# A change to a kernel

A Trainium2 kernel in raw Bass. Each change is traced through the code before it is run; then its result is given, and at the end why.

## The inputs

From the reference program:

~~~python
D_MODEL = 1024
BATCH = 1
SEQ = 512
DEPTH = 2
DEC_BATCH = 8
DEC_SEQ = 16
PAST_LEN = 512
CHUNK = 64
N_EVEN = (DEPTH + 1) // 2
N_ODD = DEPTH // 2
HEAD_DIM = 64
MIX_WIDTH = D_MODEL
FOX_WIDTH = MIX_WIDTH // 2
FOX_HEADS = FOX_WIDTH // HEAD_DIM
RW_WIDTH = MIX_WIDTH - FOX_WIDTH
RW_HEADS = RW_WIDTH // HEAD_DIM
W_LORA = 64
A_LORA = 64
G_LORA = 128
FOX_COLS = 3 * FOX_WIDTH + FOX_HEADS
RW_OFF_W = 3 * RW_WIDTH
RW_OFF_A = RW_OFF_W + W_LORA
RW_OFF_G = RW_OFF_A + A_LORA
RW_COLS = RW_OFF_G + G_LORA
EVEN_IN = FOX_COLS + RW_COLS
Q_BLOCK = 128
GM_CHUNK = 128
GM_GROUPS = 8
GM_WIDTH = D_MODEL
GM_GDIM = GM_WIDTH // GM_GROUPS
D_FF = 2816
FFN_RES_SCALE = 0.5
RMS_EPS = 1e-6
LN_EPS = 1e-5
GN_EPS = 64e-5
kernel_name = 'fox_rwkv7_gmlp_streaming_step'
~~~

The reference program's inputs, by name, type and shape:

~~~text
x_prompt: float32 [1, 512, 1024]
x_sample: float32 [8, 16, 1024]
cache_fox_k: float32 [1, 8, 512, 8, 64]
cache_fox_v: float32 [1, 8, 512, 8, 64]
cache_fox_logf: float32 [1, 8, 512, 8]
state_rwkv: float32 [1, 8, 8, 64, 64]
state_rwkv_shift: float32 [1, 8, 1, 1792]
norm_g: float32 [2, 6, 1024]
ffn_w_in: float32 [2, 2, 1024, 5632]
ffn_w_out: float32 [2, 2, 2816, 1024]
even_w_in: float32 [1, 1024, 3336]
fox_bf: float32 [1, 8]
rw_mu: float32 [1, 1792]
rw_w0: float32 [1, 512]
rw_w2: float32 [1, 64, 512]
rw_a0: float32 [1, 512]
rw_a2: float32 [1, 64, 512]
rw_g2: float32 [1, 128, 512]
rw_kk: float32 [1, 512]
rw_ka: float32 [1, 512]
rw_rk: float32 [1, 8, 64]
rw_ln_g: float32 [1, 512]
rw_ln_b: float32 [1, 512]
even_w_out: float32 [1, 1024, 1024]
gm_w_in: float32 [1, 1024, 2048]
gm_ln_g: float32 [1, 1024]
gm_ln_b: float32 [1, 1024]
gm_w_s: float32 [1, 8, 128, 128]
gm_b_s: float32 [1, 8, 128]
gm_w_out: float32 [1, 1024, 1024]
~~~

## The kernel

This version passes the check below. Parts that the changes do not touch are left out, as marked.

~~~python
import math
from contextlib import ExitStack
import concourse.bass as bass
from concourse import mybir
F32 = mybir.dt.float32
F32R = mybir.dt.float32r
ALU = mybir.AluOpType
ACT = mybir.ActivationFunctionType
AX = mybir.AxisListType.X
P = 128
D = 1024
KD = D // P
# ... lines 13 to 21 left out
FOXH, HEAD = 8, 64
# ... lines 23 to 27 left out
EVEN_BANKS = (4, 5, 6, 7, 0)
ODD_BANKS = (1, 2, 3, 4, 5)
# ... lines 30 to 38 left out
    at, out = 0, {}
# ... lines 40 to 44 left out
RW_DVE = {
# ... lines 46 to 53 left out
    "streams": """
        gk0 gk1 y_bonus-- y_gate-- tn2 qn2 lo-- tn3 qn3 yc- qn4 y0 u yt spread yc yn- y_bonus- y_gate- yn sadd0 s0 lo- y_bonus
        sadd1 s1 y_gate lo sadd2 s2 sadd3 s3 so1 so3
    """.split(),
}
RW_ACT = {
    "first": """
# ... lines 61 to 72 stand in the diff
RW_PE = {
    "first": """
# ... lines 75 to 98 stand in the diff
    at, n = {}, 0
    for body in range(-1, TT):
        for name in steps["first" if body < 0 else "prompt" if body < TT - 1 else "streams"]:
            if name[-1] != "-" or body >= name.count("-"):
                n += 1
                at[name.rstrip("+-"), body + name.count("+") - name.count("-")] = n
    return at
RWC = {"tril_p": P, "tril_s": P, "levels": 6 * HEAD, "two_heads": P, "eye": HEAD, "stream_rows": 4,
# ... lines 107 to 115 left out
def build(nc, io):
    ctx = ExitStack()
    with ctx:
# ... lines 119 to 138 left out
        with ExitStack() as unsplit:
            reset_p, reset_s, lt_odd, t9 = (unsplit.enter_context(nc.sbuf_tensor(n, [P, 512], F32))[:, :]
# ... lines 141 to 153 left out
        ident = sb("ident", [P, P])
# ... lines 155 to 172 left out
        with ExitStack() as even:
# ... lines 174 to 199 left out
            with ExitStack() as wkv:
# ... lines 201 to 203 left out
                lora_wa, lora_g = wb("lora_wa", [P, 512]), wb("lora_g", [P, 512])
                tanh_w, sig_g = wb("tanh_w", [P, P]), wb("sig_g", [P, P])
# ... lines 206 to 209 left out
                gate = [wb("gate0", [P, 512])]
# ... lines 211 to 213 left out
                bonus = [wb("bonus0", [P, 512]), wb("bonus1", [P, 512]), bonus2]
# ... lines 215 to 246 left out
        def level_mask(lv):
            return rwc["levels"][:, (lv - 1) * HEAD:lv * HEAD]
# ... lines 249 to 253 left out
        prompt_state = state[1]
        gB_even, gK = (norm_buf[:, D * i:D * i + D].rearrange("p (h c) -> p h c", h=8) for i in range(2))
        gB = [gB_even, gB_odd]
        q_inv, t_inv, y1, lt_even = (norm_buf[:, 512 * i:512 * i + 512] for i in range(4, 8))
        lt_m = [lt_even, lt_odd]
        b_tok, k_tok, v_tok, a_tok = (xn_buf[:, 512 * i:512 * i + 512] for i in range(4))
        raw0, raw1 = (pair_raw[i][:, :, :].rearrange("p k c -> p (k c)") for i in range(2))
        G, u_tok, bT, kT = raw0[:, 0:512], raw0[:, 512:1024], raw1[:, 0:512], raw1[:, 512:1024]
# ... lines 262 to 264 left out
        spread_u, spread_v = (rwflat[:, 4096 + 2048 * i:6144 + 2048 * i].rearrange("p (h s v) -> p h s v", h=8, s=4)
                              for i in range(2))
        ps = ctx.enter_context(nc.psum_tensor("ps", [P, 8, 512], F32))
# ... lines 268 to 306 left out
        s_rwd, s_rwa, s_rwe, s_rwp = (sem(f"rw_{n}_steps") for n in ("dve", "act", "pe", "pool"))
# ... lines 308 to 343 left out
        def sp_row(sp, i, base, half_base, src):
            if early(i, base) is not None:
                return
            last = i - 2 if early(i - 2, base) is None else i - 6
            sp.wait_ge(s_row_lo, base + last + 3)
# ... lines 349 to 440 left out
        def row_products(pe, kt, base, left_hi, left_lo, g, k, t):
            i, bank = g * kt + k, (ODD_BANKS if g % 2 else EVEN_BANKS)[t]
# ... lines 443 to 484 left out
        def splits_and_outputs(kt, groups, split, evict, last=True, first=0):
# ... lines 486 to 672 left out
        def act_ffn(act, f, m):
            before_m = FFN_NORM[f]
            for c in range(FF_CHUNKS):
                n0, r0, h0, g0 = ffn_counts(f"ffn{f}", c)
                p, k0, hb = SUMMED_FROM[c], summed_base(f, c), hid_base(f, c)
                def tile(j, m=None):
# ... lines 679 to 690 left out
                    else:
                        for dst, src in two_banks(flat_silu, 0, m):
                            ins = act.activation(dst, src, ACT.Silu)
                        ins.then_inc(s_pair_read[0], 1)
# ... lines 695 to 758 left out
        def dve_sums(dve, slot, q, raw):
            gate, up = raw_slot[slot]
            dve.wait_ge(s_wide_raw[slot][1], raw)
            dve.tensor_tensor(sums[:, 0, :, :], up[:, 0:4, :], up[:, 4:8, :], ALU.add).then_inc(s_sum, 1)
            dve.wait_ge(s_wide_raw[slot][0], raw)
            dve.wait_ge(s_sum, q * 4 + 1)
            dve.tensor_tensor(sums[:, 1, :, :], sums[:, 0, :, :], gate[:, 0:4, :], ALU.subtract).then_inc(s_sum, 1)
            dve.tensor_tensor(up[:, 0:4, :], gate[:, 0:4, :], up[:, 0:4, :], ALU.subtract).then_inc(s_sum, 1)
# ... lines 767 to 782 left out
        def dve_high_tokens(dve, f):
            raw = yflat.rearrange("p (k c) -> p k c", k=KD)
            dve.wait_ge(s_alo, 5 * FFN_NORM[f] + TT)
            for k in (0, 4):
                dve.tensor_tensor(raw[:, k:k + 4, :], act_hi[:, k:k + 4, :].bitcast(F32),
                                  act_lo[:, k:k + 4, :].bitcast(F32), ALU.add).then_inc(s_low_k if k == 0 else s_tsum, 1)
# ... lines 789 to 805 left out
        def dve_ffn(dve, f):
            for c in range(FF_CHUNKS):
# ... lines 808 to 810 left out
                def tile(j, m=None):
# ... lines 812 to 825 left out
                    else:
                        for (dst, src), (left, _) in zip(two_banks(flat_hid, 2, m), two_banks(flat_silu, 0, m)):
                            ins = dve.tensor_tensor(dst, left, src, ALU.mult)
                        ins.then_inc(s_pair_read[1], 1)
# ... lines 830 to 843 left out
                def summed_tile(j, n, q, slot, last, raw=None):
# ... lines 845 to 851 left out
                    dve.tensor_tensor(hid[:, 1, :], fifth[:, :], ps[:, B_BANK, 0:HALF], ALU.add).then_inc(s_joined, 1)
# ... lines 853 to 856 left out
                    dve.tensor_tensor(silu[:, 1, :], silu[:, 1, :], ps[:, E_BANK, 0:HALF], ALU.add).then_inc(s_joined, 1)
# ... lines 858 to 904 left out
                def evict(g, t):
                    wait_output(dve, g, t, FF_K, r0, g0)
                    bank = (ODD_BANKS if g % 2 else EVEN_BANKS)[t]
                    dst = y[:, t, g * 512:(g + 1) * 512]
                    if c == 0:
                        dve.tensor_copy(dst, ps[:, bank, :]).then_inc(s_evict, 1)
                    else:
                        dve.wait_ge(s_evict, g0 * TT + 1)
                        dve.tensor_tensor(dst, dst, ps[:, bank, :], ALU.add).then_inc(s_evict, 1)
# ... lines 914 to 1010 left out
        def dve_norm(dve, m, scale, evict):
            dve.wait_ge(s_sq[0], 10 * (m - 1) + TT)
            dve.tensor_scalar(stat[:, 7, :], stat[:, 0, :], 1 / D / scale ** 2, RMS_EPS / scale ** 2,
                              ALU.mult, ALU.add).then_inc(s_bias, 1)
            dve.wait_ge(s_gpost, 16 * m)
            for s in range(TT):
# ... lines 1017 to 1032 left out
                dve.scalar_tensor_tensor(out=x[:, s, :], in0=y[:, s, :], scalar=stat[:, 2, s:s + 1],
                                         in1=x[:, s, :], op0=ALU.mult, op1=ALU.add).then_inc(s_xnew, 1)
# ... lines 1035 to 1072 left out
        def sp_even_in(sp):
# ... lines 1074 to 1076 left out
            sp.dma_start(bf_all[:, :], io["fox_bf"].broadcast_to([P, FOXH])).then_inc(s_f_raw, 16)
# ... lines 1078 to 1095 left out
            for k in range(KD):
# ... lines 1097 to 1101 left out
                if 2 <= k < 6:
                    pair = slice(2 * SEQ * (k - 2), 2 * SEQ * (k - 1))
                    sp.dma_start(norm_buf[:, pair], c8_memory[:, pair].broadcast_to([P, 2 * SEQ])).then_inc(s_cr, 16)
        def pe_even_in(pe):
# ... lines 1106 to 1109 left out
            pe.transpose(ps[:, 5, 128:240], shift_rows[:, :], ident[0:112, 0:112]).then_inc(s_par, 1)
# ... lines 1111 to 1164 left out
        def act_even_in(act):
# ... lines 1166 to 1168 left out
            def tile(n, dst, last, scale=1.0):
# ... lines 1170 to 1172 left out
                if n is n0:
                    for to, src in two_banks(dst, 0, 1):
                        ins = act.activation(to, src, ACT.Copy, scale=scale)
                    ins.then_inc(s_pair_read[0], 1)
# ... lines 1177 to 1221 left out
        def dve_even_in(dve):
# ... lines 1223 to 1226 left out
            def tile(n, dst, last, scale=None):
# ... lines 1228 to 1230 left out
                if n is n0:
                    for to, src in two_banks(dst, 2, 1):
                        ins = dve.tensor_scalar(to, src, scale, None, ALU.mult)
                    ins.then_inc(s_pair_read[1], 1)
# ... lines 1235 to 1247 left out
            dve.tensor_tensor(logf[:, :, :], ps[:, 4, 0:TT * FOXH].rearrange("p (t h) -> p t h", h=FOXH),
                              bf_all[:, :].rearrange("p (o h) -> p o h", o=1).broadcast_to([P, TT, FOXH]),
                              ALU.add).then_inc(s_z, 1)
            for c in range(2):
                ins = dve.memset(prev[c][:, 0:1], 0.0)
            ins.then_inc(s_mu0, 1)
# ... lines 1254 to 1266 left out
            for j in range(NRW):
# ... lines 1268 to 1278 left out
                for c in range(2):
# ... lines 1280 to 1284 left out
                    dve.scalar_tensor_tensor(out=halves(rw, i), in0=wide(2 * c), scalar=mu_rest[:, i:i + 1],
                                             in1=prev[c][:, 0:TOK].rearrange("p (a b) -> p a b", a=2),
                                             op0=ALU.mult, op1=ALU.add).then_inc(s_pair_read[c], 1)
# ... lines 1288 to 1355 left out
        def dve_prompt(dve):
# ... lines 1357 to 1367 left out
            def inverse(n):
# ... lines 1369 to 1379 left out
            def turned(n):
                p, qt, kl, b = pstep(n)
                dve.wait_ge(s_pt, 2 * n + 2)
                if n >= 2:
                    dve.wait_ge(s_o, n - 1)
                dve.tensor_copy(prob_t[n % 2][1][:, 0:kl], ps[:, 5, 0:kl]).then_inc(s_ptd, 1)
# ... lines 1386 to 1405 left out
        def pool_prompt(pool):
            def mask(n):
# ... lines 1408 to 1411 left out
                pool.tensor_tensor(block, block, causal.rearrange("p (o c) -> p o c", o=1).broadcast_to([P, 2, P]),
                                   ALU.add).then_inc(s_mask, 1)
# ... lines 1414 to 1493 left out
        def pe_streams(pe, step):
# ... lines 1495 to 1518 left out
            def scores(b):
# ... lines 1520 to 1528 left out
                pe.matmul(ps[:, 5, 0:P], sel_all[:, b, :], c_all[:, SEQ:TOK], start=False, stop=False,
                          skip_group_check=True)
                pe.matmul(ps[:, 5, 0:P], ident[:, :], new_mask[:, b, :], start=False, stop=True,
                          skip_group_check=True).then_inc(s_sc2, 1)
# ... lines 1533 to 1550 left out
            def turn_out(b):
                pe.wait_ge(s_on2, b + 1)
                pe.transpose(ps[:, 7, P:2 * P], out2, ident[:, :]).then_inc(s_ot2, 1)
# ... lines 1554 to 1579 left out
        def act_streams(act, step):
# ... lines 1581 to 1591 left out
            def turned(b):
                act.wait_ge(s_pt2, b + 1)
                if b:
                    act.wait_ge(s_o2, b)
                act.activation(prob_t2[:, :], flat[:, 6 * 512:6 * 512 + TOK], ACT.Copy).then_inc(s_ptr2, 1)
# ... lines 1597 to 1619 left out
        def dve_streams(dve, step):
# ... lines 1621 to 1641 left out
            def outputs(b):
                dve.wait_ge(s_oh2, b + 1)
                for h in range(2):
                    ins = dve.tensor_tensor(diagonal(act_lo, h, b), products(h), diagonal(act_hi, h, b).bitcast(F32),
                                            ALU.subtract)
                ins.then_inc(s_ol2, 1)
# ... lines 1648 to 1687 left out
        def pool_streams(pool):
# ... lines 1689 to 1699 left out
            pool.tensor_copy(logf_all[:, :].rearrange("p (b h) -> p b h", b=2 * NSEQ),
                             logf[:, 4:5, :].broadcast_to([P, 2 * NSEQ, FOXH]))
            pool.tensor_copy(k_new, qk[:, 4:8, SEQ:TOK]).then_inc(s_qkn, 1)
        F4 = lambda a: a.rearrange("p (k c) -> p k c", k=4)
        H8 = lambda a: a.rearrange("p (h c) -> p h c", h=8)
        def stretch(v, n, c):
            return v.rearrange("p (k o) -> p k o", o=1).broadcast_to([P, n, c])
        def same(v, n):
            return v.rearrange("p (o c) -> p o c", o=1).broadcast_to([P, n, v.shape[-1]])
        def head(j, h):
# ... lines 1710 to 1715 stand in the diff
            return rw[:, a:b, columns_of(X)]
        def chunked(a, n):
            return a.rearrange("p k (n c) -> p k n c", n=n)
        def centred(X):
            return (t6, t7) if X == LAST else (yc, ysq)
        def decays(X):
            return (t2_streams, NSEQ) if X == TT - 1 else (t2_prompt, 2)
        def each_head():
            return [(j, h, 4 * h + j) for j in range(4) for h in range(2)]
        V, A, E, L = (step_counts(steps) for steps in (RW_DVE, RW_ACT, RW_PE, RW_POOL))
        def stepper(signal, steps, body):
            names = iter([n for n in steps[body if isinstance(body, str) else "prompt"]
                          if n[-1] != "-" or isinstance(body, str) or body >= n.count("-")])
            def step(ins, name):
                assert next(names) == name, name
                ins.then_inc(signal, 1)
# ... lines 1732 to 1734 left out
        def sp_rwkv_loads(sp):
# ... lines 1736 to 1739 left out
            sp.dma_start(lora_wa[0:64, :], io["rw_w2"][0]).then_inc(s_rwc, 16)
            sp.dma_start(lora_wa[64:128, :], io["rw_a2"][0]).then_inc(s_rwc, 16)
            sp.dma_start(lora_g[:, :], io["rw_g2"][0]).then_inc(s_rwc, 16)
# ... lines 1743 to 1746 left out
        def sp_rwkv(sp):
# ... lines 1748 to 1754 left out
            sp.wait_ge(s_rwe, E["ts3", -1])
            sp_early_rows(sp, r0, range(2, 6), even_out_row)
            sp.wait_ge(s_rwa, A["prompt_state", LAST])
            for h in range(2):
                sp.dma_start(io["rs_p"][0, 0].rearrange("(p h) v k -> h v p k", h=2)[h],
                             prompt_state[part(h), :].rearrange("p (j k) -> p j k", j=4)).then_inc(s_rsp, 16)
# ... lines 1761 to 1763 left out
            sp.wait_ge(s_rwe, E["su0", LAST])
# ... lines 1765 to 1783 left out
        def act_sigmoid(act, X, step, i):
            act.wait_ge(s_rwe, E["lora_wa", X])
            for j in range(4):
                n = 4 * i + j
                ins = act.activation(F4((t0, t5)[i])[:, j, :], flat[:, 4 * 512 + P * n:4 * 512 + P * n + P], ACT.Tanh,
# ... lines 1789 to 1795 left out
        def act_gate(act, X, step):
            act.wait_ge(s_rwe, E["lora_g", X])
# ... lines 1798 to 1801 left out
        def act_inverse(act, X, step):
            act.wait_ge(s_rwa, A["log", X])
# ... lines 1804 to 1806 left out
        def dve_sig_g(dve, X, step):
            dve.wait_ge(s_rwa, A["tanh_g", X])
            step(dve.tensor_scalar(sig_g[:, :], sig_g[:, :], 0.5, 0.5, ALU.mult, ALU.add), "sig_g+")
        def dve_scan(dve, X, step):
            dve.wait_ge(s_rwa, A["sig_w", X])
# ... lines 1812 to 1814 left out
        def dve_kmod(dve, X, step):
            dve.wait_ge(s_rwa, A["sig_a", X])
            if X:
                dve.wait_ge(s_rwp, L["rk", X - 1])
# ... lines 1819 to 1823 left out
        def dve_floor(dve, X, step):
            dve.wait_ge(s_rwe, E["norm", X])
            step(dve.tensor_scalar(t7, ps[:, 7 if X else 2, :], 1e-24, None, ALU.max), "floor+")
        def dve_rbar_khat(dve, X, step):
            t2, n = decays(X)
            dve.wait_ge(s_rwa, A["p_inv", X])
# ... lines 1830 to 1836 left out
        def dve_abar(dve, X, step):
            t2, n = decays(X)
            dve.wait_ge(s_rwa, A["inverse", X])
# ... lines 1840 to 1843 left out
                                          op0=ALU.mult, op1=ALU.mult), "abar+")
        def dve_bhat(dve, X, step):
            step(dve.scalar_tensor_tensor(out=t6, in0=t5, scalar=1.0, in1=t6, op0=ALU.add, op1=ALU.mult), "kka+")
            dve.wait_ge(s_rwd, V["kka", X])
            step(dve.scalar_tensor_tensor(out=bT, in0=t6, scalar=0.5, in1=t3, op0=ALU.mult, op1=ALU.mult), "bhat+")
        def dve_bonus(dve, X, step):
# ... lines 1850 to 1855 stand in the diff
            step(pool.tensor_tensor(F4(t9), mixed(X, 0, 4), F4(t8), ALU.mult), "rk+")
        def pe_lora_wa(pe, X, step):
            pe.wait_ge(s_rwa, A["tanh_w", X])
            if X:
                pe.wait_ge(s_rwa, A["k_tok", X - 1])
            for p in range(4):
                c = slice(p * P, (p + 1) * P)
                pe.matmul(ps[:, 4, c], lora_wa[0:64, c], tanh_w[0:64, :], start=True, stop=True)
                mm = pe.matmul(ps[:, 5, c], lora_wa[64:128, c], mixed(X, 12, 13)[64:128, 0, :], start=True, stop=True)
            step(mm, "lora_wa+")
        def pe_lora_g(pe, X, step):
            pe.wait_ge(s_rwd, V["sig_g", X])
            if X:
                pe.wait_ge(s_rwa, A["v_tok", X - 1])
# ... lines 1870 to 1873 left out
        def pe_norm(pe, X, step):
            pe.wait_ge(s_rwa, A["kk_sq", X])
            if X == 1:
                pe.wait_ge(s_rwa, A["G", 0])
# ... lines 1878 to 1880 left out
        def pe_bonus(pe, X, step):
            pe.wait_ge(s_rwd, V["floor", X])
            pe.wait_ge(s_rwp, L["rk", X])
# ... lines 1884 to 1894 left out
        def act_states_turn(act, j, step):
            act.wait_ge(s_rwe, E[f"ts{j}", -1])
# ... lines 1897 to 1935 left out
        def pe_gram_b(pe, X, step):
            pe.wait_ge(s_rwd, V["bhat", X])
            pe.wait_ge(s_rwa, A["W", X - 1] if X else A["ts3", -1])
            step(pe_gram(pe, X, bT, 1), "gram_b+")
        def pe_grams_and_turns(pe, X, step):
            def turn(src, bank):
                for p in range(4):
# ... lines 1943 to 1952 stand in the diff
                pe.wait_ge(s_rwd, V["u1", X - 1])
            else:
                pe.wait_ge(s_rwa, A["ts1", -1])
            step(pe_gram(pe, X, kT, 0), "gram_k")
            if X:
                pe.wait_ge(s_rwd, V["sadd0", X - 1])
            step(turn(F4(bT), 4), "turn_b")
# ... lines 1960 to 1964 left out
            else:
                pe.wait_ge(s_rwa, A["gate", X])
# ... lines 1967 to 1969 left out
            else:
                pe.wait_ge(s_rwd, V["bonus", X])
            step(turn(ar[X % 2][:, :, 0, :], 7), "turn_a")
        def pe_y1(pe, X, step, lv):
            lt = lt_m[lv % 2]
            pe.wait_ge(s_rwp, L[f"lt{lv}", X])
            if lv == 2:
                pe.wait_ge(s_rwa, A["t_first", X])
# ... lines 1978 to 2002 stand in the diff
                                   start=True, stop=True)
            step(mm, f"qn{lv}")
        def pe_G(pe, X, step):
            pe.wait_ge(s_rwa, A["a_tok", X])
            pe.wait_ge(s_rwd, V["gk1", X])
            for j, h, hh in each_head():
                for c in range(2):
                    mm = pe.matmul(ps[part(c), 7, part(hh)], gK[part(c), hh, 0:64], v_tok[part(c), head(j, h)],
                                   start=True, stop=True)
            step(mm, "G")
        def pe_mean(pe, X, step):
            pe.wait_ge(s_rwa, A["yt1", X])
            pe.wait_ge(s_rwa, A["G", X + 1])
            step(pe.matmul(ps[:, 7, :], two_heads, y_t, start=True, stop=True), "mean-")
        def pe_var(pe, X, step, bank):
            pe.wait_ge(s_rwa, A["y_sq", X])
# ... lines 2019 to 2025 stand in the diff
                    mm = pe.matmul(ps[part(c), h, part(j)], q_inv[part(c), part(hh)], G[part(c), part(hh)],
                                   start=(j == 0), stop=False, skip_group_check=True)
            step(mm, "U")
            for j, h, hh in each_head():
                for c in range(2):
                    mm = pe.matmul(ps[part(h), 2 + c, part(j)], a_tok[part(c), head(j, h)], q_inv[part(c), part(hh)],
                                   start=True, stop=True)
            step(mm, "W")
        def pe_chunk(pe, X, step, c):
# ... lines 2035 to 2038 left out
            pe.wait_ge(s_rwa, A["W", X])
            pe.wait_ge(s_rwe, E["U", X])
# ... lines 2041 to 2044 left out
            if c:
                pe.wait_ge(s_rwd, V["bonus", X + 1])
            elif X:
                pe.wait_ge(s_rwa, A["y_log", X - 1])
            else:
                pe.wait_ge(s_rwa, A["gate", X + 1])
# ... lines 2051 to 2058 left out
            for j, h, hh in each_head():
                mm = pe.matmul(ps[part(h), 4 + c, part(j)], b_tok[part(c), head(j, h)], u_tok[part(c), part(hh)],
                               start=False, stop=(j == 3), skip_group_check=True)
            step(mm, f"BU{c}")
            pe.wait_ge(s_rwe, E[f"YB{c}", X])
            for src, keys in ((v_tok, gK), (u_tok, gB[X % 2])):
                for j, h, hh in each_head():
                    mm = pe.matmul(ps[part(h), 6 + c, part(j)],
                                   src[part(c), head(j, h)] if src is v_tok else src[part(c), part(hh)],
# ... lines 2068 to 2079 stand in the diff
            pe_y1(pe, X, step, 2)
            pe_lora_wa(pe, X + 1, step)
            pe_tn(pe, X, step, 2)
            pe_qn(pe, X, step, 2)
            pe_G(pe, X, step)
            pe_lora_g(pe, X + 1, step)
# ... lines 2086 to 2092 left out
            pe_qn(pe, X, step, 4)
            pe_y1(pe, X, step, 5)
            pe_norm(pe, X + 1, step)
            if X:
                pe.wait_ge(s_rwa, A["gate", X + 1])
                pe_var(pe, X - 1, step, 6)
# ... lines 2099 to 2106 stand in the diff
            pe_chunk(pe, X, step, 0)
            pe_chunk(pe, X, step, 1)
        def pe_rwkv_streams(pe):
            X = LAST
            step = stepper(s_rwe, RW_PE, "streams")
            pe_grams_and_turns(pe, X, step)
            pe.wait_ge(s_rwd, V["s1", X - 1])
            pe.wait_ge(s_rwa, A["k_tok", X])
# ... lines 2115 to 2130 left out
            pe.wait_ge(s_rwa, A["prompt_state", X])
            pe.wait_ge(s_rwa, A["W", X])
# ... lines 2133 to 2139 left out
            pe.wait_ge(s_rwa, A["uST", X])
            pe.wait_ge(s_rwe, E["U", X])
# ... lines 2142 to 2167 left out
            pe.wait_ge(s_rwa, A["y_sq", X])
            step(pe.matmul(ps[:, 1, :], two_heads, centred(X)[1], start=True, stop=True), "var")
            def state_update(j):
                if j:
                    pe.wait_ge(s_rwd, V[f"sadd{j - 1}", X])
                pe.wait_ge(s_rwp, L["spread_u", X])
# ... lines 2174 to 2189 left out
            pe.wait_ge(s_rwa, A["y_log", X - 1])
# ... lines 2191 to 2200 left out
            pe.wait_ge(s_rwa, A["y_log", X])
            state_turn(0)
            rows(6)
            pe.wait_ge(s_rwd, V["sadd3", X])
            state_turn(1)
            pe.wait_ge(s_rwa, A["so0", X])
            state_turn(2)
            rows(7)
            state_turn(3)
# ... lines 2210 to 2223 stand in the diff
        def act_W(act, X, step):
            act.wait_ge(s_rwe, E["W", X])
            step(act.activation(ar[X % 2][:, :, 0, :].rearrange("p j (c t) -> p c j t", c=2),
                                ps[:, 2:4, 0:256].rearrange("p c (j t) -> p c j t", j=4), ACT.Copy), "W")
        def act_u(act, X, step, c):
            act.wait_ge(s_rwe, E[f"WS{c}", X])
            step(act.activation(u_tok[part(c), 0:256], ps[part(c), 0, 0:256], ACT.Copy), f"u{c}")
        def act_yt(act, X, step, c):
            act.wait_ge(s_rwe, E[f"YA{c}", X])
# ... lines 2233 to 2239 left out
        def act_y_log(act, X, step, bank, tail):
            act.wait_ge(s_rwe, E["var", X])
            step(act.activation(centred(X)[1], ps[:, bank, :], ACT.Ln, bias=eps[:, 2:3], scale=1 / HEAD), "y_log" + tail)
        def act_y_root(act, X, step, tail):
            act.wait_ge(s_rwa, A["y_log", X])
            step(act.activation(centred(X)[1], centred(X)[1], ACT.Exp, scale=-0.5), "y_inverse" + tail)
        def act_y_affine(act, X, step, name):
            act.wait_ge(s_rwd, V["yn", X])
            for j in range(4):
                ins = act.activation(F4(centred(X)[0])[:, j, :], F4(centred(X)[0])[:, j, :], ACT.Identity, bias=p_lnb[:, j:j + 1],
# ... lines 2250 to 2286 left out
        def act_rwkv_streams(act):
# ... lines 2288 to 2290 left out
            act.wait_ge(s_rwe, E["prompt_state", X])
            step(act.activation(prompt_state[:, :], ps[:, 5, 0:256], ACT.Copy), "prompt_state")
            act_y1(act, X, step, 2)
            act_y_hi(act, X - 2, step, "hi--")
            act_y1(act, X, step, 3)
            act_G(act, X, step)
            act_y1(act, X, step, 4)
            act_y_square(act, X - 1, step, "y_sq-")
            r0 = before("even_out", 1)
# ... lines 2300 to 2306 stand in the diff
            act.wait_ge(s_rwe, E["ra", X])
            step(act.activation(u_state.rearrange("p (j q t) -> p j q t", j=4, q=NSEQ), from_states(0), ACT.Copy), "uST")
            act.wait_ge(s_rwe, E["UT", X])
            step(act.activation(u_tok[:, 0:256], ps[:, 0, 0:256], ACT.Copy), "u")
            act_y_log(act, X - 1, step, 2, "-")
            act_y_root(act, X - 1, step, "-")
            act_y_square(act, X, step, "y_sq")
# ... lines 2314 to 2319 left out
            def state(j):
                act.wait_ge(s_rwe, E[f"so{j}", X])
# ... lines 2322 to 2335 left out
        def dve_gram_b(dve, X, step, h):
            dve.wait_ge(s_rwe, E["gram_b", X])
# ... lines 2338 to 2344 left out
        def dve_gram_k(dve, X, step):
            dve.wait_ge(s_rwe, E["gram_k", X])
            for h in range(2):
                step(dve.tensor_tensor(gK[:, 4 * h:4 * h + 4, :], F4(ps[:, h, :]),
                                       same(rwc["tril_s" if X == LAST else "tril_p"], 4), ALU.mult), f"gk{h}")
        def dve_tn(dve, X, step, lv):
            dve.wait_ge(s_rwe, E[f"tn{lv}", X])
            if lv == 2:
# ... lines 2353 to 2359 stand in the diff
            step(dve.tensor_tensor(q_inv, q_inv, ps[:, 3, :], ALU.add), f"qn{lv}")
        def dve_yc(dve, X, step, bank, name):
            dve.wait_ge(s_rwe, E["mean", X])
            if 0 < X < LAST:
                dve.wait_ge(s_rwa, A["hi", X - 1])
                dve.wait_ge(s_rwd, V["lo", X - 1])
            step(dve.scalar_tensor_tensor(out=centred(X)[0], in0=ps[:, bank, :], scalar=-1 / HEAD, in1=y_t,
                                          op0=ALU.mult, op1=ALU.add), name)
        def dve_yn(dve, X, step, name):
            dve.wait_ge(s_rwa, A["y_inverse", X])
            dve.wait_ge(s_rwd, V["yc", X])
            step(dve.tensor_tensor(centred(X)[0], centred(X)[0], centred(X)[1], ALU.mult), name)
        def dve_y_bonus(dve, X, step, name):
            dve.wait_ge(s_rwa, A["y_affine", X])
            dve.wait_ge(s_rwd, V["bonus", X])
# ... lines 2375 to 2378 left out
        def dve_lo(dve, X, step, name):
            dve.wait_ge(s_rwd, V["y_gate", X])
            dve.wait_ge(s_rwa, A["hi", X])
            step(dve.tensor_tensor(act_lo[:, 4:8, columns_of(X)], F4(centred(X)[0]), act_hi[:, 4:8, columns_of(X)].bitcast(F32),
                                   ALU.subtract), name)
        def dve_u(dve, X, step, c):
            dve.wait_ge(s_rwe, E[f"WS{c}", X])
            step(dve.tensor_copy(u_tok[part(c), 256:512], ps[part(c), 1, 0:256]), f"u{c}")
        def dve_state(dve, X, step, c):
            old, new = (state[(c + i) % 2][:, :] for i in range(2))
            dve.wait_ge(s_rwe, E[f"BU{c}", X])
# ... lines 2390 to 2435 left out
        def dve_rwkv_streams(dve):
# ... lines 2437 to 2453 left out
            dve.wait_ge(s_rwa, A["uST", X])
            step(dve.tensor_copy(y_state.rearrange("p (j q t) -> p j q t", j=4, q=NSEQ), from_states(1)), "y0")
            dve.wait_ge(s_rwe, E["UT", X])
            step(dve.tensor_copy(u_tok[:, 256:512], ps[:, 1, 0:256]), "u")
            dve.wait_ge(s_rwe, E["Y", X])
# ... lines 2459 to 2464 left out
            def state_add(j):
                S = streams_state[:, j, :, :]
                dve.wait_ge(s_rwe, E[f"su{j}", X])
# ... lines 2468 to 2473 left out
            def state_out_of(j):
                dve.wait_ge(s_rwe, E[f"so{j}", X])
                step(dve.tensor_copy(state_out[:, j, :, :], ps[:, SO_BANK[j], :].rearrange("p (s k) -> p s k", s=NSEQ)),
                     f"so{j}")
            def evict(g, t):
                wait_output(dve, g, t, KD, r0, g0)
                bank = (ODD_BANKS if g % 2 else EVEN_BANKS)[t]
                dve.tensor_copy(y[:, t, g * 512:(g + 1) * 512], ps[:, bank, :]).then_inc(s_evict, 1)
# ... lines 2482 to 2504 left out
            return lambda t: evict(1, t)
        def over_streams(a, n):
            return a.rearrange("p (h o v) -> p h o v", h=n, o=1).broadcast_to([P, n, 4, HEAD])
        def streams_mask(n):
            return stream_rows.rearrange("p (o s u) -> p o s u", o=1, u=1).broadcast_to([P, n, 4, HEAD])
# ... lines 2510 to 2520 stand in the diff
                pool_lt(pool, X, step, lv)
            pool_rk(pool, X + 1, step)
            pool_lt(pool, X, step, 6)
            pool_lt(pool, X + 1, step, 2)
        def pool_rwkv_streams(pool):
# ... lines 2526 to 2531 stand in the diff
                                         v_tok.rearrange("p (j h v) -> p j h v", j=4, h=2)[:, :, h:h + 1, :]
# ... lines 2533 to 2538 stand in the diff
        def sp_mixer_out(sp, stage, w, load_next, first=0, last=OUT_N * KD, ahead=LOAD_AHEAD):
            r0 = before(stage, 1)
            for i in range(first, last):
                n, k = i // KD, i % KD
                if i == OUT_N * KD - ahead:
# ... lines 2544 to 2555 left out
        def dve_mixer_out(dve, stage, first=0):
            r0, g0 = before(stage, 1), before(stage, 2)
            def evict(g, t):
                wait_output(dve, g, t, KD, r0, g0)
                bank = (ODD_BANKS if g % 2 else EVEN_BANKS)[t]
                dve.tensor_copy(y[:, t, g * 512:(g + 1) * 512], ps[:, bank, :]).then_inc(s_evict, 1)
# ... lines 2562 to 2582 left out
        def sp_gmlp(sp):
# ... lines 2584 to 2596 left out
            sp.dma_start(ln_g[:, :], io["gm_ln_g"].broadcast_to([P, D])).then_inc(s_gm, 16)
            sp.dma_start(ln_b[:, :], io["gm_ln_b"].broadcast_to([P, D])).then_inc(s_gm, 16)
# ... lines 2599 to 2626 left out
        def pe_gmlp(pe):
# ... lines 2628 to 2700 left out
            def head(rows, t):
                pe.wait_ge(s_glo, t + 1)
                for k in rows:
                    if t == 0:
                        pe.wait_ge(s_row_lo, r1 + k + 3)
                    row_products(pe, KD, r1, act_hi, act_lo, 0, k, t)
# ... lines 2707 to 2720 left out
        def act_gmlp(act):
            n0, r0, g0 = (before("gm_in", i) for i in range(3))
            r1 = before("gm_out", 1)
            def tile(j, last, m=None):
                act.wait_ge(s_pair_read[1], n0 + j + 1)
                act.activation(warm[:, :], eps[:, 0:1], ACT.Gelu)
                for c in range(2):
# ... lines 2728 to 2732 left out
                    else:
                        for dst, src in two_banks(u_cols[:, c, :], 2 * c, m):
                            ins = act.activation(dst, src, ACT.Gelu)
                        ins.then_inc(s_pair_read[c], 1)
# ... lines 2737 to 2762 left out
            def hi(t):
# ... lines 2764 to 2797 left out
        def dve_gmlp(dve):
# ... lines 2799 to 2831 left out
            for i, bank in enumerate((1, 2)):
                dve.tensor_tensor(u_bias[:, 4 * i:4 * i + 4, SEQ:TOK], u_cols[:, 4 * i:4 * i + 4, SEQ:TOK],
                                  ps[:, bank, :].rearrange("p (g t) -> p g t", g=4), ALU.mult).then_inc(s_ub, 1)
# ... lines 2835 to 2843 left out
            def mean(t):
                dve.wait_ge(s_evict, (g0 + 1) * TT + t + 2)
                dve.tensor_scalar(ln_stat[:, 2, t:t + 1], ln_stat[:, 0, t:t + 1], ln_stat[:, 1, t:t + 1], -1 / D,
                                  ALU.add, ALU.mult).then_inc(s_mean, 1)
            def inverse(n, tiles):
# ... lines 2849 to 2863 left out
            def plus_bias(t):
                cols = slice(t * P, (t + 1) * P)
                dve.wait_ge(s_gu, t + 1)
                dve.tensor_tensor(gated[t % 2], gated[t % 2], u_bias[:, :, cols], ALU.add).then_inc(s_gated, 1)
# ... lines 2868 to 2902 left out
            dve.tensor_tensor(v_new, v_new, ln_b[:, :], ALU.add).then_inc(s_v_new, 1)
# ... lines 2904 to 2937 left out
        def _(pool):
            pool.memset(ident[:, :], 0.0).then_inc(s_const, 1)
# ... lines 2940 to 3012 left out
        def _(pe):
# ... lines 3014 to 3027 left out
            pe.wait_ge(s_rwa, A["so2", 4])
            pe.wait_ge(s_rwd, V["so3", 4])
# ... lines 3030 to 3086 left out
~~~

## The check

Each version is built for the chip and then run in the instruction-level simulator with its race detector on. The run must end, and the outputs must be finite and agree with the reference within bounds. A version can fail by a data race, a semaphore race, a deadlock, NaN or inf, wrong values, a read of memory that it has not written, or a refusal by the build. The simulator fills memory that was never written with NaN and refuses most reads of bytes that still belong to an earlier tile. The race detector takes semaphore waits and drains, with what follows from them, as order. Queue order serves between TensorE's matmuls and transposes, except in the row-tile case below; on another engine it does not order a compute instruction's write after an earlier compute instruction's read, whatever the distance. It also counts as data races, when nothing orders them, two engines on one PSUM bank and 32-partition quadrant, reads included; two matmuls from different row tiles of one tiling mode into one bank and quadrant; and two Pool instructions in which different Q7 cores both read or both write the same 16 partitions, the cores being counted from each operand's start partition. A wait on an engine's compute instruction covers its earlier compute instructions. Most reads of SBUF or PSUM bytes last written under another tensor's name are refused, padding included.

## Change 1, to the kernel above

~~~diff
--- before.py
+++ after.py
@@ -61,12 +61,12 @@
         tanh_w+ tanh_g+ kk_sq+ sig_w+ sig_a+ p+ p_inv+ log+ inverse+ ts2 ts3 ts0 ts1 gate+
     """.split(),
     "prompt": """
-        tanh_w+ tanh_g+ t_first b_tok k_tok v_tok a_tok y1a2 y1b2 hi-- sig_w+ G y1a3 y1b3 sig_a+
-        kk_sq+ gate+ y1a4 y1b4 y_sq- p+ p_inv+ y1a5 y1b5 log+ y_log- y1a6 y1b6 y_inverse- inverse+ W
+        tanh_w+ tanh_g+ t_first b_tok k_tok v_tok a_tok y12 hi-- sig_w+ G y13 sig_a+
+        kk_sq+ gate+ y14 y_sq- p+ p_inv+ y15 log+ y_log- y16 y_inverse- inverse+ W
         u0 y_affine- u1 yt0 yt1
     """.split(),
     "streams": """
-        t_first b_tok k_tok v_tok a_tok prompt_state y1a2 y1b2 hi-- y1a3 y1b3 G y1a4 y1b4 y_sq- W uST
+        t_first b_tok k_tok v_tok a_tok prompt_state y12 hi-- y13 G y14 y_sq- W uST
         u y_log- y_inverse- y_sq y_affine- y_log y_inverse hi- y_affine hi so0 so2
     """.split(),
 }
@@ -75,24 +75,24 @@
         lora_wa+ norm+ lora_g+ ts0 ts1 ts2 ts3 bonus+ gram_b+
     """.split(),
     "prompt": """
-        q_turn gram_k turn_b turn_k turn_v turn_a y1a2 y1b2 lora_wa+ tn2 qn2 G lora_g+ y1a3 y1b3
-        mean- tn3 qn3 y1a4 y1b4 tn4 qn4 y1a5 y1b5 norm+ var- tn5 qn5 y1a6 y1b6 KV0 KV1 qn6 U W bonus+
+        q_turn gram_k turn_b turn_k turn_v turn_a y12 lora_wa+ tn2 qn2 G lora_g+ y13
+        mean- tn3 qn3 y14 tn4 qn4 y15 norm+ var- tn5 qn5 y16 KV qn6 U W bonus+
         WS0 YB0 gram_b+ BU0 YA0 WS1 YB1 BU1 YA1
     """.split(),
     "streams": """
-        q_turn gram_k turn_b turn_k turn_v turn_a prompt_state y1a2 y1b2 tn2 qn2 G y1a3 y1b3 tn3 qn3
-        mean- y1a4 y1b4 qn4 U W ra var- UT Y mean var su0 su1 su2 su3 so0 so1 so2 so3
+        q_turn gram_k turn_b turn_k turn_v turn_a prompt_state y12 tn2 qn2 G y13 tn3 qn3
+        mean- y14 qn4 U W ra var- UT Y mean var su0 su1 su2 su3 so0 so1 so2 so3
     """.split(),
 }
 RW_POOL = {
     "first": """
-        rk+ lt2+
+        rk+ lt2a+ lt2+
     """.split(),
     "prompt": """
-        lt3 lt4 lt5 rk+ lt6 lt2+
+        lt3a lt3 lt4a lt4 lt5a lt5 rk+ lt6a lt6 lt2a+ lt2+
     """.split(),
     "streams": """
-        lt3 spread_v lt4 spread_u
+        lt3a lt3 spread_v lt4a lt4 spread_u
     """.split(),
 }
 def step_counts(steps):
@@ -1710,6 +1710,8 @@
             return slice(P * j + HEAD * h, P * j + HEAD * h + HEAD)
         def part(n):
             return slice(HEAD * n, HEAD * n + HEAD)
+        def turned(h, c):
+            return c ^ h
         def columns_of(X):
             return slice(P * X, P * X + P)
         def mixed(X, a, b):
@@ -1850,6 +1852,8 @@
             dve.wait_ge(s_rwe, E["bonus", X])
             step(dve.tensor_tensor(F4(bonus[X % 3][:, :]), F4(ps[:, 7, :]), mixed(X, 8, 12), ALU.mult), "bonus+")
         def pool_rk(pool, X, step):
+            if X:
+                pool.wait_ge(s_rwp, L["rk", X] - 1)
             pool.wait_ge(s_rwd, V["kmod", X])
             if X:
                 pool.wait_ge(s_rwe, E["bonus", X - 1])
@@ -1943,10 +1947,10 @@
                     mm = pe.transpose(ps[:, bank, p * P:(p + 1) * P], src[:, p, :], ident[:, :])
                 return mm
             pe.wait_ge(s_rwd, V["q_unit", X])
-            for hh in range(8):
+            for j, h, hh in each_head():
                 for c in range(2):
-                    mm = pe.matmul(ps[part(c), 2, part(hh)], q_inv[part(c), part(hh)], ident[part(c), part(c)],
-                                   start=True, stop=True)
+                    mm = pe.matmul(ps[part(turned(h, c)), 2 + h, part(j)], q_inv[part(c), part(hh)],
+                                   ident[part(c), part(c)], start=True, stop=True)
             step(mm, "q_turn")
             if X:
                 pe.wait_ge(s_rwa, A["u0", X - 1])
@@ -1978,25 +1982,24 @@
                 pe.wait_ge(s_rwd, V["gk1", X])
             else:
                 pe.wait_ge(s_rwd, V[f"tn{lv - 1}", X])
-            for bank in range(2):
-                for hh in range(4 * bank, 4 * bank + 4):
-                    for c in range(2):
-                        mm = pe.matmul(ps[part(c), bank, part(hh % 4)], lt[part(c), part(hh)], t_inv[part(c), part(hh)],
-                                       start=True, stop=True)
-                step(mm, f"y1{'ab'[bank]}{lv}")
+            for j, h, hh in each_head():
+                for c in range(2):
+                    rows = part(turned(h, c))
+                    mm = pe.matmul(ps[part(c), h, part(j)], lt[rows, part(hh)], t_inv[rows, part(hh)],
+                                   start=True, stop=True)
+            step(mm, f"y1{lv}")
         def pe_tn(pe, X, step, lv):
             if lv > 2:
                 pe.wait_ge(s_rwd, V[f"qn{lv - 1}", X])
-            for hh in range(8):
-                if hh % 4 == 0:
-                    pe.wait_ge(s_rwa, A[f"y1{'ab'[hh // 4]}{lv}", X])
+            pe.wait_ge(s_rwa, A[f"y1{lv}", X])
+            for j, h, hh in each_head():
                 for c in range(2):
-                    mm = pe.matmul(ps[part(c), 2, part(hh)], q_inv[part(c), part(hh)], y1[part(c), part(hh)],
-                                   start=True, stop=True)
+                    mm = pe.matmul(ps[part(turned(h, c)), 1 + h, part(4 + j)], q_inv[part(c), part(hh)],
+                                   y1[part(c), part(hh)], start=True, stop=True)
             step(mm, f"tn{lv}")
         def pe_qn(pe, X, step, lv):
             pe.wait_ge(s_rwd, V[f"qn{lv - 1}", X] if lv > 2 else V["q_unit", X])
-            pe.wait_ge(s_rwa, A[f"y1b{lv}", X])
+            pe.wait_ge(s_rwa, A[f"y1{lv}", X])
             for hh in range(8):
                 for c in range(2):
                     mm = pe.matmul(ps[part(c), 3, part(hh)], y1[part(c), part(hh)], q_inv[part(c), part(hh)],
@@ -2019,7 +2022,7 @@
             step(pe.matmul(ps[:, bank, :], two_heads, centred(X)[1], start=True, stop=True), "var-")
         def pe_U_W(pe, X, step, last):
             pe.wait_ge(s_rwd, V[f"qn{last}", X])
-            pe.wait_ge(s_rwa, A[f"y1b{last}", X])
+            pe.wait_ge(s_rwa, A[f"y1{last}", X])
             pe.wait_ge(s_rwa, A["G", X])
             for j, h, hh in each_head():
                 for c in range(2):
@@ -2068,12 +2071,13 @@
                                    keys[part(c), hh, 64:128], start=False, stop=(j == 3 and src is u_tok),
                                    skip_group_check=True)
             step(mm, f"YA{c}")
-        def pe_KV(pe, X, step, c):
+        def pe_KV(pe, X, step):
             pe.wait_ge(s_rwa, A["sig_a", X + 1])
             for j, h, hh in each_head():
-                mm = pe.matmul(ps[part(h), 4 + c, part(j)], k_tok[part(c), head(j, h)], v_tok[part(c), head(j, h)],
-                               start=(j == 0), stop=False, skip_group_check=True)
-            step(mm, f"KV{c}")
+                for c in range(2):
+                    mm = pe.matmul(ps[part(h), 4 + c, part(j)], k_tok[part(c), head(j, h)], v_tok[part(c), head(j, h)],
+                                   start=(j == 0), stop=False, skip_group_check=True)
+            step(mm, "KV")
         def pe_rwkv_tile(pe, X):
             step = stepper(s_rwe, RW_PE, X)
             pe_grams_and_turns(pe, X, step)
@@ -2099,8 +2103,7 @@
             pe_tn(pe, X, step, 5)
             pe_qn(pe, X, step, 5)
             pe_y1(pe, X, step, 6)
-            pe_KV(pe, X, step, 0)
-            pe_KV(pe, X, step, 1)
+            pe_KV(pe, X, step)
             pe_qn(pe, X, step, 6)
             pe_U_W(pe, X, step, 6)
             pe_bonus(pe, X + 1, step)
@@ -2210,14 +2213,13 @@
         SO_BANK = (1, 2, 1, 3)
         def act_tokens(act, X, step):
             act.wait_ge(s_rwe, E["q_turn", X])
-            step(act.activation(t_inv, ps[:, 2, :], ACT.Copy), "t_first")
+            step(act.activation(t_inv.rearrange("p (h c) -> p h c", h=2), ps[:, 2:4, 0:256], ACT.Copy), "t_first")
             for bank, name, dst in ((4, "b", b_tok), (5, "k", k_tok), (6, "v", v_tok), (7, "a", a_tok)):
                 act.wait_ge(s_rwe, E[f"turn_{name}", X])
                 step(act.activation(dst, ps[:, bank, :], ACT.Copy), f"{name}_tok")
         def act_y1(act, X, step, lv):
-            for i, name in enumerate("ab"):
-                act.wait_ge(s_rwe, E[f"y1{name}{lv}", X])
-                step(act.activation(y1[:, 256 * i:256 * i + 256], ps[:, i, 0:256], ACT.Copy), f"y1{name}{lv}")
+            act.wait_ge(s_rwe, E[f"y1{lv}", X])
+            step(act.activation(y1.rearrange("p (h c) -> p h c", h=2), ps[:, 0:2, 0:256], ACT.Copy), f"y1{lv}")
         def act_G(act, X, step):
             act.wait_ge(s_rwe, E["G", X])
             step(act.activation(G, ps[:, 7, :], ACT.Copy), "G")
@@ -2300,7 +2302,7 @@
             def rows(*which):
                 for i in which:
                     act_split_row(act, i, r0, r0 // 2)
-            act.wait_ge(s_rwe, E["y1b3", X])
+            act.wait_ge(s_rwe, E["y13", X])
             act.wait_ge(s_rwd, V["y_gate", X - 2])
             rows(0, 1, 2, 3)
             act_W(act, X, step)
@@ -2353,7 +2355,8 @@
                 dve.wait_ge(s_rwa, A["t_first", X])
             else:
                 dve.wait_ge(s_rwd, V[f"tn{lv - 1}", X])
-            step(dve.tensor_tensor(t_inv, t_inv, ps[:, 2, :], ALU.add), f"tn{lv}")
+            T = t_inv.rearrange("p (h c) -> p h c", h=2)
+            step(dve.tensor_tensor(T, T, ps[:, 1:3, 256:512], ALU.add), f"tn{lv}")
         def dve_qn(dve, X, step, lv):
             dve.wait_ge(s_rwe, E[f"qn{lv}", X])
             dve.wait_ge(s_rwd, V["q_unit" if lv == 2 else f"qn{lv - 1}", X])
@@ -2510,11 +2513,18 @@
         def pool_lt(pool, X, step, lv):
             pool.wait_ge(s_rwd, V["q_unit" if lv == 2 else "gb1", X])
             if lv > 3:
-                pool.wait_ge(s_rwe, E[f"y1b{lv - 2}", X])
+                pool.wait_ge(s_rwe, E[f"y1{lv - 2}", X])
             if lv == 2 and X:
-                pool.wait_ge(s_rwe, E["y1b6", X - 1])
-            step(pool.tensor_tensor(H8(lt_m[lv % 2]), gB[X % 2][:, :, 0:64], same(level_mask(lv), 8), ALU.mult),
-                 f"lt{lv}" + "+" * (lv == 2))
+                pool.wait_ge(s_rwe, E["y16", X - 1])
+            lt, grams, mask = H8(lt_m[lv % 2]), gB[X % 2][:, :, 0:64], level_mask(lv)
+            pool.wait_ge(s_rwp, L[f"lt{lv}a", X] - 1)
+            step(pool.tensor_tensor(lt[:, 0:4], grams[:, 0:4], same(mask, 4), ALU.mult), f"lt{lv}a" + "+" * (lv == 2))
+            pool.wait_ge(s_rwp, L[f"lt{lv}a", X])
+            for c in range(2):
+                ins = pool.tensor_tensor(lt[part(turned(1, c)), 4:8], grams[part(c), 4:8],
+                                         mask[part(c)].rearrange("p (o c) -> p o c", o=1).broadcast_to([HEAD, 4, HEAD]),
+                                         ALU.mult)
+            step(ins, f"lt{lv}" + "+" * (lv == 2))
         def pool_rwkv_tile(pool, X):
             step = stepper(s_rwp, RW_POOL, X)
             for lv in (3, 4, 5):
@@ -2526,6 +2536,7 @@
             X = LAST
             step = stepper(s_rwp, RW_POOL, "streams")
             pool_lt(pool, X, step, 3)
+            pool.wait_ge(s_rwp, L["lt3", X])
             pool.wait_ge(s_rwa, A["v_tok", X])
             for h in range(2):
                 ins = pool.tensor_tensor(spread_v[:, 4 * h:4 * h + 4, :, :],
@@ -2533,6 +2544,7 @@
                                          .broadcast_to([P, 4, 4, HEAD]), streams_mask(4), ALU.mult)
             step(ins, "spread_v")
             pool_lt(pool, X, step, 4)
+            pool.wait_ge(s_rwp, L["lt4", X])
             pool.wait_ge(s_rwa, A["u", X])
             step(pool.tensor_tensor(spread_u[:, 0:4, :, :], over_streams(u_tok[:, 0:256], 4), streams_mask(4), ALU.mult),
                  "spread_u")
~~~

### Trace

1. The diff by hunk.
   - RW_ACT and RW_PE: `y1a`/`y1b` merge into `y1{lv}`, `KV0 KV1` into `KV`. RW_POOL gains `lt{lv}a` before each `lt{lv}`.
   - `turned(h, c)` = c ^ h is added.
   - `pool_rk`: a self-wait for X > 0.
   - `q_turn`: output moves from bank 2 to banks 2 and 3, columns 0:256, with halves swapped for h = 1.
   - `pe_y1`: lt and t_inv are read at `rows`; output goes to bank h.
   - `pe_tn`: output goes to banks 1 and 2, columns 256:512. `pe_qn` and `pe_U_W`: renamed waits.
   - `pe_KV`: one loop over both chunks, banks 4 and 5.
   - ACT `t_first` reads banks 2:4; `y1` reads banks 0:2 in one instruction. DVE `tn` reads banks 1:3.
   - `pool_lt`: three instructions, two of them crossing 64 partitions. `spread_v` and `spread_u` gain self-waits.

2. Layout. `each_head` gives hh = 4h + j, so part(hh) runs over columns 0:256 for h = 0 and 256:512 for h = 1. Bank 2+h at part(j) becomes t_inv column 256h + 64j = part(hh), so `t_first` keeps head order. For h = 1, chunk c is stored in partition half 1-c. `q_turn`: lhsT = q_inv[part(c), part(hh)], rhs = ident[part(c), part(c)], giving the transpose in half c^h. `pe_y1`: lt and t_inv both at rows c^h, output at half c, so y1 keeps the plain layout. `pe_tn`: q_inv and y1 at half c, output at c^h, added to t_inv in the same half. The values agree.

3. Is lt turned likewise? `lt[part(turned(1, c)), 4:8]` takes grams[part(c), 4:8] and mask[part(c)]. For c = 0 rows 64:128 receive chunk 0; for c = 1 rows 0:64 receive chunk 1. Heads 0:4 stay in place. Matmul operands share partitions. H8 indexing with two indices leaves the third dimension whole. Closed for values.

4. Row tiles. A matmul with K = 64 on part(c) is in row tile c. In `q_turn`, before, c determined both row and output quadrant, so bank 2 quadrant pair c had one row tile. Now bank 2+h, output half c^h, row tile c: in bank 2 (h = 0) half c is row c; in bank 3 (h = 1) half 1-c is row c. Each bank and half has a single row tile. `pe_tn`: bank 1+h, the same pattern. `pe_y1`: bank h, output half c, row c^h: bank 0 row c, bank 1 row 1-c. Each bank and half again has one.

5. Between successive groups. tn writes bank 1 columns 256:512 (h = 0, half c, row c), and y1 writes bank 1 (h = 1, half c, row 1-c): the same bank and half from different row tiles. Are they separated? tn waits for A["y1{lv}"], which follows E["y1{lv}"], so the y1 matmuls have finished. Next y1{lv+1} waits V["tn{lv}"], which waits E["tn{lv}"]. Ordered. tn's h = 1 writes bank 2, half 1-c from row c; `q_turn` wrote bank 2, half c from row c, finished through t_first. W writes bank 2+c, half h, row c: bank 2 row 0, bank 3 row 1. It comes after V["qn6"] and A["y16"]; is tn5 finished? y16 waited V["tn5"]. qn writes bank 3, half c, row c; `q_turn` wrote bank 3 half 1-c from row c, so differing row tiles, but qn waits A["y12"], which follows y12, which waited t_first. Closed.

6. `pe_KV` next. `ps[part(h), 4 + c, part(j)]`, row c: bank 4 row 0, bank 5 row 1, as before. The j = 0 start appears once per (h, c): bank 4+c, quadrants of half h, so each zero region is opened by its own first matmul, and other heads follow with start=False. Interleaving banks does not mix regions. The next user `qn6` is bank 3. The order inside RW_PE, "y16 KV qn6", matches the code.

7. Bank sharing by engines. Does DVE `tn` reading banks 1:3 meet PE or ACT? It runs after E["tn{lv}"]. At that moment PE may issue qn{lv} (bank 3), G and, in the streams, mean (bank 7), and lora_g (bank left out). For tile X+1 = 1 or more norm uses 7, as `dve_floor` reads `7 if X else 2`. var- for X-1 is issued with bank 6 and lies before tn5. In the streams var- comes after W with ACT reading bank 2, when tn3 is long done. ACT's y1{lv} reads banks 0:2, and PE tn{lv} writes bank 1 only after waiting for it. The next y1{lv+1} waits for DVE tn{lv}. DVE gram_k reads banks 0 and 1; y12 waits V["gk1"].

8. `t_first` reads banks 2 and 3 while PE goes on: gram_k writes banks 0 and 1, turns 4 to 7. Does `q_turn` writing bank 3 now meet an old reader of bank 3? Bank 3 was used by W and qn of X-1. ACT's "W" of X-1 reads banks 2:4, as it did, so the old `q_turn` in bank 2 already needed it done; `pe_gram_b` waits A["W", X - 1] and precedes `q_turn` of X. What does gram_b write? The body of `pe_gram`, called with `(pe, X, bT, 1)`, sits in left-out lines; with flag 1 the banks are probably 2 and 3, given the W wait, and gram_k with 0 reads `ps[:, h, :]`. Its DVE reader `dve_gram_b` takes h = 0, 1 and makes gb0, gb1. `q_turn` waits V["q_unit", X].

9. Does q_unit come after both gram_b reads? The old `q_turn` wrote bank 2 only, so the new bank 3 access needs gb1 covered. The order of DVE names gb0, gb1, q_unit is left out. q_unit is built from q_inv for all eight heads, which uses the inverse seeds of both gram halves; `pool_lt` at lv 2 waits only `q_unit` and reads grams[:, 0:8], both halves of gB, while for lv 3 it waits "gb1". So lv 2 needs only the 0:64 columns that q_unit comes after, and gb1 may be later than q_unit. If the grams take columns by half (0:64 and 64:128 of every head), `dve_gram_b(.., h)` could still read bank 2+h after q_unit.

10. Test that. gB[:, :, 0:64] for all heads must be ready at q_unit, since the passing `lt2` reads 4:8 too. If h is a head half (as gram_k's `gK[:, 4 * h:4 * h + 4, :]` with bank h), both halves must precede q_unit for `lt2` to be race free, so both banks have been read. If instead gb1 means another column split, bank 3 might be read late. The signature with h and the mirrored gram_k favour head halves; then waiting "gb1" at lv 3 is either the last of the two or a stricter wait. The deciding lines are left out, but the passing lt2 supports completion of both head halves.

11. Pool. `lt{lv}a` waits L["lt{lv}a"] - 1, all earlier Pool steps. The two turned halves write after the wait on lt{lv}a: c = 0 reads partitions 0:64 and writes 64:128; c = 1 reads 64:128 and writes 0:64. Cores counted from each operand's start: the c = 0 instruction on partitions 0:64 uses cores by start partition, output cores differ from input cores. Do two instructions both read or both write the same 16 partitions through different cores? c = 0 reads 0:64 and c = 1 reads 64:128; writes are likewise disjoint. Against lt{lv}a: the wait closes it. Against the later rk, the new wait L["rk"] - 1 covers lt5; for X = 0 rk has no predecessor. spread_v and spread_u wait for lt3 and lt4. The first lt2a waits L - 1 = rk's count, 1. `step(ins)` increments on the second half only; a wait on an engine's compute instruction covers its earlier compute instructions.

12. WAR on lt: lt{lv} overwrites the buffer read by y1{lv-2}; the wait on E["y1{lv-2}"] precedes. For lv 3 with lt_odd, the last reader is y15 of X-1; lt2 of X waited E["y16", X - 1]. gB[X % 2] rewriting is governed by the wait on E["gram_b", X] in `dve_gram_b`, with names `lt..` unchanged and `lt{lv}` the last part. Pool operands have matching 64-partition counts, all in SBUF; the mask slice starts with its gram slice, so both inputs share a start.

13. Names. The left-out lines could still name "y1a"/"y1b" or "KV1", which would be a KeyError. `pe_chunk` prints no such use, and every printed use is renamed. `turned` is defined in the outer scope; local functions named `turned` in `dve_prompt` and `act_streams` are local only. ACT `y1` now has one output of 512 columns over two banks, 3-D, legal for ScalarE. DVE `tn` has one PSUM input.

14. The riskiest access is `q_turn` into bank 3 against the gram_b reader, closed as far as printed by `pool_lt`'s q_unit wait on both head halves. The next riskiest is the crossed row tiles on bank 1, closed by the y1, tn, y1 wait chain. No printed fault remains, so the forecast is that the check passes.

Verdict before the run: it passes the check (chance of passing: 77 in 100).

### Result

The version passed the check. It also gave the right result on a Trainium2 chip.

## Why change 1 passed

A near version failed with a data race:

~~~text
RaceCondition: Serialization hazard (Pool instruction with Q7 core 4 writing SBUF partitions 64-79 then Pool instruction with Q7 core 0 writing SBUF partitions 64-79): the earlier instruction is Pool instruction #50 and engine Pool is only synchronized with Pool instructions through #49 when the current instruction issues; two Q7 cores both reading, or both writing, the same 16 SBUF partitions at the same time can corrupt data and hang the Pool engine (seen on trn2 hardware). Make the Pool engine wait for the earlier instruction's completion before it issues the current one.
Earlier instruction:
[cut]
~~~

From that version to this one:

~~~diff
--- before.py
+++ after.py
@@ -87,11 +87,11 @@
 RW_POOL = {
     "first": """
-        rk+ lt2+
+        rk+ lt2a+ lt2+
     """.split(),
     "prompt": """
-        lt3 lt4 lt5 rk+ lt6 lt2+
+        lt3a lt3 lt4a lt4 lt5a lt5 rk+ lt6a lt6 lt2a+ lt2+
     """.split(),
     "streams": """
-        lt3 spread_v lt4 spread_u
+        lt3a lt3 spread_v lt4a lt4 spread_u
     """.split(),
 }
@@ -1853,4 +1853,6 @@
             step(dve.tensor_tensor(F4(bonus[X % 3][:, :]), F4(ps[:, 7, :]), mixed(X, 8, 12), ALU.mult), "bonus+")
         def pool_rk(pool, X, step):
+            if X:
+                pool.wait_ge(s_rwp, L["rk", X] - 1)
             pool.wait_ge(s_rwd, V["kmod", X])
             if X:
@@ -2516,5 +2518,7 @@
                 pool.wait_ge(s_rwe, E["y16", X - 1])
             lt, grams, mask = H8(lt_m[lv % 2]), gB[X % 2][:, :, 0:64], level_mask(lv)
-            pool.tensor_tensor(lt[:, 0:4], grams[:, 0:4], same(mask, 4), ALU.mult)
+            pool.wait_ge(s_rwp, L[f"lt{lv}a", X] - 1)
+            step(pool.tensor_tensor(lt[:, 0:4], grams[:, 0:4], same(mask, 4), ALU.mult), f"lt{lv}a" + "+" * (lv == 2))
+            pool.wait_ge(s_rwp, L[f"lt{lv}a", X])
             for c in range(2):
                 ins = pool.tensor_tensor(lt[part(turned(1, c)), 4:8], grams[part(c), 4:8],
@@ -2533,4 +2537,5 @@
             step = stepper(s_rwp, RW_POOL, "streams")
             pool_lt(pool, X, step, 3)
+            pool.wait_ge(s_rwp, L["lt3", X])
             pool.wait_ge(s_rwa, A["v_tok", X])
             for h in range(2):
@@ -2540,4 +2545,5 @@
             step(ins, "spread_v")
             pool_lt(pool, X, step, 4)
+            pool.wait_ge(s_rwp, L["lt4", X])
             pool.wait_ge(s_rwa, A["u", X])
             step(pool.tensor_tensor(spread_u[:, 0:4, :, :], over_streams(u_tok[:, 0:256], 4), streams_mask(4), ALU.mult),
~~~

The place most easily broken is the half swap on Pool. `lt[:, 0:4]` is written over 128 partitions, so core 4 writes partitions 64-79. The next instruction, c = 0, writes `lt[part(turned(1, c)), 4:8]` at rows 64:128; its output starts at 64, so core 0 writes 64-79. The columns differ, but the rule concerns partitions. That rule and the core counting come from the check and the message, and the hazard is real on trn2. The Trainium skill adds that consecutive Pool instructions are no barrier between cores.

The near version issued the first part with no increment, and nothing waited for it before the loop. Its message names core 4, then core 0, both writing 64-79, with Pool synchronized only through #49 when #50 is the earlier one. The likely pair is that write and the c = 0 instruction.

Here the first part increments as `lt{lv}a`, and `pool.wait_ge(s_rwp, L[f"lt{lv}a", X])` precedes the loop. The c = 0 and c = 1 instructions read disjoint halves and write disjoint halves. Going back to full-width work is covered too: by `L[f"lt{lv}a", X] - 1`, by `L["rk", X] - 1`, and by the `lt3` and `lt4` waits before the spreads. What omitting these alone would do was not run.

This version also gave the right result on the chip.

The trace in hindsight. The forecast was right. Step 11 decided it: it asks about cores on shared partitions and closes each direction by a wait, though without stating the pair, core 4 against core 0 on 64-79. Step 14 ranks `q_turn` as riskiest; the near run points to Pool.

False: step 9, lv 2 "waits only `q_unit`"; for X > 0 it also waits `E["y16", X - 1]`. Step 11, "rk has no predecessor"; it has none among the counted steps, but Pool runs other instructions, such as `pool.memset(ident[:, :], 0.0)`. Step 11 also, "output cores differ from input cores"; counted from each operand's start, cores 0 to 3 serve both the input and the output of each turned half, and only the partitions differ. Step 13, "one output of 512 columns over two banks"; the output is `y1` in SBUF, and the input spans banks 0 and 1, 256 columns each.

Steps 8 to 10 rested on left-out gram_b lines; the passing run settles that doubt for the simulator.

To carry over. When a full-width Pool instruction is split so that a part starts at another partition, count the cores from each operand's start and look for a completion wait on both sides of the shifted part, even where the columns are disjoint.
